# A change to a kernel

A Trainium2 kernel in raw Bass. Each change is traced through the code before it is run; then its result is given, and at the end why.

## The inputs

From the reference program:

~~~python
D_MODEL = 1024
BATCH = 1
SEQ = 512
DEPTH = 1
HEAD_DIM = 64
N_Q_HEADS = D_MODEL // HEAD_DIM
N_KV_HEADS = N_Q_HEADS // 4
D_CONV = D_MODEL
CONV_WIDTH = 3
WINDOW = 128
BLOCK = 128
D_FF = ((8 * D_MODEL // 3 + 127) // 128) * 128
EPS = 1e-6
SPLITS = [D_CONV, D_CONV, D_CONV,
          N_Q_HEADS * HEAD_DIM, N_KV_HEADS * HEAD_DIM, N_KV_HEADS * HEAD_DIM,
          D_MODEL, D_MODEL]
D_IN = sum(SPLITS)
kernel_name = "hybrid_gated_conv_swa_encoder_block"
_drawn_inputs = setup_inputs
def setup_inputs(seed: int = 0) -> dict:
    key = jax.random.key(seed)
    ks = jax.random.split(key, 16)
    nrm = jax.random.normal
    f32 = jnp.float32
    L, D = DEPTH, D_MODEL
    return {
        "x": nrm(ks[0], (BATCH, SEQ, D), f32),
        "c": nrm(ks[1], (BATCH, D), f32),
        "w_ada": nrm(ks[2], (L, D, 6 * D), f32) * (0.5 * D ** -0.5),
        "b_ada": nrm(ks[3], (L, 6 * D), f32) * 0.01,
        "norm1_gain": 1.0 + 0.02 * nrm(ks[4], (L, D), f32),
        "w_in": nrm(ks[5], (L, D, D_IN), f32) * D ** -0.5,
        "conv_w": nrm(ks[6], (L, CONV_WIDTH, D_CONV), f32) * CONV_WIDTH ** -0.5,
        "q_gain": 1.0 + 0.02 * nrm(ks[7], (L, HEAD_DIM), f32),
        "k_gain": 1.0 + 0.02 * nrm(ks[8], (L, HEAD_DIM), f32),
        "sink": 0.5 * nrm(ks[9], (L, N_Q_HEADS), f32),
        "w_o": nrm(ks[10], (L, D, D), f32) * D ** -0.5,
        "norm2_gain": 1.0 + 0.02 * nrm(ks[11], (L, D), f32),
        "w_up": nrm(ks[12], (L, D, 2 * D_FF), f32) * D ** -0.5,
        "ffn_conv_w": nrm(ks[13], (L, CONV_WIDTH, D_FF), f32) * CONV_WIDTH ** -0.5,
        "ffn_conv_b": 0.01 * nrm(ks[14], (L, D_FF), f32),
        "w_down": nrm(ks[15], (L, D_FF, D), f32) * D_FF ** -0.5,
    }
def setup_inputs(seed=0):
    import zlib
    import numpy as np
    out = dict(_drawn_inputs(seed))
    spreads = {}
    factors = {'b_ada': 4.606,
     'norm1_gain': 7.692,
     'q_gain': 200.0,
     'k_gain': 200.0,
     'sink': 8.0,
     'norm2_gain': 64.0,
     'ffn_conv_b': 200.0}
    for name, (base, spread) in spreads.items():
        noise = np.random.default_rng([zlib.crc32(name.encode()), seed]).standard_normal(out[name].shape)
        drawn = base * np.exp(spread * noise) if base else spread * noise
        out[name] = __import__('jax').numpy.asarray(drawn.astype(out[name].dtype))
    for name, factor in factors.items():
        out[name] = (out[name] * factor).astype(out[name].dtype)
    return out
~~~

## The kernel

This version passes the check below. Parts that the changes do not touch are left out, as marked.

~~~python
import concourse.bass as bass
from concourse import mybir
from contextlib import ExitStack
import numpy as np
class Tally:
    def __init__(self, eng, sem):
        self.eng, self.sem, self.n, self.turn = eng, sem, 0, 0
    def enter(self, i, per):
        self.start, self.per, self.turn = self.n, per, i * per
    def leave(self, turns):
        assert self.n - self.start == self.per, (self.n - self.start, self.per)
        self.n, self.turn = self.start + turns * self.per, 0
# ... lines 13 to 18 left out
def encoder_block(nc, x, c, w_ada, b_ada, norm1_gain, w_in, conv_w, q_gain, k_gain, sink, w_o,
# ... lines 20 to 22 left out
    MUL, ADD, SUB, MAX = ALU.mult, ALU.add, ALU.subtract, ALU.max
    P = 128
    S, D = x.shape[1], x.shape[2]
    KT = D // P
    NB = S // P
    HD = q_gain.shape[1]
    H = D // HD
    KV = H // 4
    HG = H // KV
    FF = w_down.shape[1]
    FT = FF // P
    PC = 2 * P
# ... lines 35 to 45 left out
    NM = len(MIX)
    P_MIX = 2
    P_WO = P_MIX + NM * KV
    P_UP = P_WO + D // PC
    P_DOWN = P_UP + 2 * (FF // PC)
    CH = [8, 8, FT - 16]
# ... lines 52 to 57 left out
    HT = KT // 2
    RING = 8
# ... lines 60 to 65 left out
    out_v = out[0].rearrange("(b p) n -> p b n", p=P)
    ctx = ExitStack()
    with ctx:
        def sb(name, shape, dt=fp32, into=ctx):
            return into.enter_context(nc.sbuf_tensor(name, shape, dt))
        def sem(name):
            return ctx.enter_context(nc.semaphore(name))
        h_hi = sb("h_hi", [P, KT, S], f32r)
        h_lo = sb("h_lo", [P, KT, S], f32r)
        xT = sb("xT", [P, KT, S])
        w_raw = sb("w_raw", [P, 2, 8, PC])
        w_hi = sb("w_hi", [P, 2, 2, 8, P], f32r)
        w_lo = sb("w_lo", [P, 2, 2, 8, P], f32r)
# ... lines 79 to 82 left out
        ident = sb("ident", [P, P])
        ones = sb("ones", [P, P])
        sink_b = sb("sink_b", [P, H])
        ndist = sb("ndist", [P, BAND])
        st = sb("st", [P, 8, 16])
        sm = sb("sm", [P, 7, NB, HG])
        a_buf = sb("a_buf", [P, 2, S])
        b_buf = sb("b_buf", [P, 2, S])
        y_buf = sb("y_buf", [P, 2, S])
        pad_f = sb("pad_f", [P, 2 * (S + 2)])
        pad = [pad_f[:, u * (S + 2):(u + 1) * (S + 2)] for u in range(2)]
        start = ExitStack()
        x_nat = sb("x_nat", [P, NB, D], into=start)
        hT = sb("hT", [P, KT, S], into=start)
# ... lines 97 to 101 left out
        merged = sb("merged", [P, KT, S], into=mixer)
        k_st = sb("k_st", [P, 2, KV, S], f32r, into=mixer)
        v_nat = sb("v_nat", [P, NB, KV * HD], into=mixer)
        q_st = sb("q_st", [P, HG, S], f32r, into=mixer)
        v_st = sb("v_st", [P, NB, 2, HD], f32r, into=mixer)
        bias = sb("bias", [P, HG, BAND], into=mixer)
        prob = sb("prob", [P, 2, HG, BAND], into=mixer)
        pt_hi = sb("pt_hi", [P, 2, HG * P], f32r, into=mixer)
        pt_lo = sb("pt_lo", [P, 2, HG * P], f32r, into=mixer)
# ... lines 111 to 113 left out
        k_nat = prob[:, 0, :, :].rearrange("p h j -> p (h j)")[:, 0:NB * KV * HD]
        k_sq = prob[:, 1, :, :].rearrange("p h j -> p (h j)")[:, 0:NB * KV * HD]
        k_T = merged[:, 0:2, :]
        channel = ExitStack()
        g_hi = sb("g_hi", [P, FT, S], f32r, into=channel)
        g_lo = sb("g_lo", [P, FT, S], f32r, into=channel)
        channel.close()
        def hb(k):
            return (a_buf, y_buf)[k % 4 // 2][:, k % 2, :]
        par_rows = w_raw[:, 1, :, :].rearrange("p k n -> p (k n)")
        bank = [ctx.enter_context(nc.psum_tensor(f"bank{i}", [P, S], fp32)) for i in range(8)]
        SC, TB, OB, MB = (2, 3), (4, 5), 6, 7
# ... lines 126 to 131 left out
        out_dma = [sem(f"out_stored{s}") for s in range(2)]
# ... lines 133 to 136 left out
        lo_ready = sem("lo_ready")
        units_done = sem("units_done")
# ... lines 139 to 149 left out
        kn_ready, kt_done, kh_done, kl_done = sem("k_normed"), sem("k_transposed"), sem("k_high"), sem("k_low")
        g_act, g_dve = sem("drained_by_act"), sem("drained_by_dve")
        score_free, t_free, o_free, m_free = sem("score_free"), sem("t_free"), sem("o_free"), sem("m_free")
        mix_free = sem("mix_free")
        q_sq, q_hi, q_lo = sem("q_squared"), sem("q_high"), sem("q_low")
        ssq_done, s_done, t_done, pt_h, pv_done = (sem("q_sums"), sem("scores"), sem("p_transposed"),
                                                   sem("pt_high"), sem("pv"))
# ... lines 157 to 162 stand in the diff
        wo_half, x2_half, sq_half, sum_half = (sem("wo_half"), sem("x2_half"), sem("x2_half_squared"),
                                               sem("x2_half_summed"))
        t2_done, h2_h, h2_ready = sem("h2_scaled"), sem("h2_high"), sem("h2_ready")
        a_free, b_free = sem("act_drained_ffn"), sem("dve_drained_ffn")
        conv_done, f_sq, z_done, f_th = sem("ffn_conv"), sem("ffn_squared"), sem("gelu_arg"), sem("gelu_tanh")
        ffn_tiles = sem("ffn_tiles")
        yt_done = sem("y_transposed")
        act_done, dve_done, pool_done = sem("act_steps"), sem("dve_steps"), sem("pool_steps")
        HS = S // 2
# ... lines 172 to 177 stand in the diff
            return n if i is None else i * per + n
        TS = [[0, 1], [2, 3, 4], [5, 6, 7], [8, 9]]
        NT = 10
        STEPS, STEPS_UP = 36, 8
        block = ctx.enter_context(nc.Block())
        @block.sync
        def _(sp):
            def load(i, per, n, src):
                if n >= 2:
                    sp.wait_ge(lo_ready, at(i, 2 * per, 2 * n - 2))
                sp.dma_start(w_raw[:, n % 2, 0:src.shape[1], :], src).then_inc(w_in_slot[n % 2], 16)
            def parameters():
# ... lines 190 to 197 left out
                sp.dma_start(par_rows[0:3 * FT, P:2 * P],
                             ffn_conv_w[0].rearrange("a (f p) -> (a f) p", p=P)).then_inc(par_in, 16)
                sp.dma_start(par_rows[3 * FT:4 * FT, P:2 * P],
# ... lines 201 to 205 left out
            for n in range(2 * KT):
# ... lines 207 to 210 left out
                elif m >= 0:
# ... lines 212 to 217 left out
                if n == 5:
                    load(None, 0, 0, wi[:, :, COL_K:COL_K + PC])
                if n == 9:
                    sp.wait_ge(par_t, 2)
                    load(None, 0, 1, wi[:, :, COL_V:COL_V + PC])
            with sp.Fori(1, KV + 1) as g1:
                g = g1 - 1
                for n in range(NM):
                    load(g, NM, P_MIX + n, wi[:, :, bass.ds(g1 * PC + (MIX[n] - PC), PC)])
# ... lines 227 to 230 left out
            for n in range(D // PC):
                load(None, 0, P_WO + n, wo[:, :, n * PC:(n + 1) * PC])
            with sp.Fori(1, FF // PC + 1) as j1:
                j = j1 - 1
                for n in range(2):
                    load(j, 2, P_UP + n, wu[:, :, bass.ds(j1 * PC + (n * FF - PC), PC)])
            with sp.Fori(1, 3) as i1:
                i = i1 - 1
                for n in range(6):
                    q, k0 = n // 3, 8 * (n % 3)
                    load(i, 6, P_DOWN + n, wd[:, k0:k0 + CH[n % 3], bass.ds(i1 * (2 * PC) + (q - 2) * PC, PC)])
        @block.gpsimd
        def _(pool):
            steps = Tally(pool, pool_done)
            def low(i, per, n):
                for u in range(2):
                    pool.wait_ge(hi_ready, at(i, 2 * per, 2 * n + u + 1))
                    pool.tensor_tensor(w_lo[:, n % 2, u], w_raw[:, n % 2, :, u * P:(u + 1) * P],
                                       w_hi[:, n % 2, u], SUB).then_inc(lo_ready, 1)
            steps.link(pool.memset(ident[:, :], 0.0))
            pool.affine_select(out=ident[:, :], in_=ident[:, :], compare_op=ALU.not_equal, fill=1.0, base=0,
                               pattern=[[-1, P]], channel_multiplier=1).then_inc(const_done, 1)
            pool.memset(ones[:, :], 1.0).then_inc(const_done, 1)
# ... lines 254 to 261 left out
            for k in range(HT, KT):
# ... lines 263 to 265 left out
            for k in range(1, HT):
                pool.wait_ge(h_h, k + 1)
                pool.wait_ge(h_f, k + 1)
                pool.tensor_tensor(h_lo[:, k, :], hb(k), h_hi[:, k, :], SUB).then_inc(h_lo_pool, 1)
            low(None, 0, 1)
            pool.wait_ge(h_ready, HT + 1)
            for h in range(HG):
                slope = float(np.float32(2.0 ** (-8.0 * (h + 1) / H)))
                pool.tensor_scalar(bias[:, h, :], ndist[:, :], slope, 1.0, MUL, MUL).then_inc(bias_done, 1)
            low(None, 0, 2)
            with pool.Fori(0, KV) as g:
                for n in range(NM):
                    if n == 5:
                        pool.wait_ge(score_free, g * (NB * HG) + (NB * HG + 2))
                    low(g, NM, P_MIX + n + 1)
# ... lines 281 to 289 stand in the diff
                for n in range(2):
                    low(j, 2, P_UP + n + 2)
            for n in range(P_DOWN + 2, P_END):
                low(None, 0, n)
        @block.scalar
        def _(act):
            steps = Tally(act, act_done)
            def high(i, per, n, units=(0, 1)):
                act.wait_ge(w_in_slot[n % 2], at(i, 16 * per // 2, 16 * (n // 2) + 16))
                if n >= 2:
                    act.wait_ge(units_done, at(i, 2 * per, 2 * n - 2))
                for u in units:
                    act.activation(w_hi[:, n % 2, u], w_raw[:, n % 2, :, u * P:(u + 1) * P],
                                   ACT.Copy).then_inc(hi_ready, 1)
# ... lines 304 to 310 stand in the diff
                act.wait_ge(x_in[b], 16)
                act.activation(hT[:, 2 * b:2 * b + 2, :].rearrange("p k n -> p (k n)"), x_nat[:, b, :], ACT.Square,
                               accum_out=st[:, 0, b:b + 1]).then_inc(x_sq, 1)
            roots = 0
            def root(i, per, n, cols, src, dst):
                act.wait_ge(var_ready, at(i, per, n + 1))
                act.activation(st[:, dst, 0:cols], st[:, src, 0:cols], ACT.Sqrt).then_inc(root_ready, 1)
# ... lines 318 to 328 left out
            for k in range(KT):
                act.wait_ge(amp_done, k // HT + 1)
                if k >= HT:
                    act.wait_ge(xr_pool, k - HT + 1)
                act.activation(h_hi[:, k, :], hT[:, k, :], ACT.Identity, bias=mod[:, k:k + 1],
                               scale=amp[:, 0, k:k + 1]).then_inc(h_h, 1)
                if k == HT - 1:
                    high(None, 0, 1)
            act.wait_ge(units_done, 2)
            act.wait_ge(h_ready, HT + 1)
            for b in range(NB):
                act.activation(k_nat[:, b * PC:(b + 1) * PC], bank[b][:, 0:PC], ACT.Copy).then_inc(g_act, 1)
            high(None, 0, 2)
            root(None, 0, 1, NB * KV, 1, 2)
            act.wait_ge(units_done, 4)
            act.activation(v_nat[:, 2, :], bank[6][:, 0:PC], ACT.Copy).then_inc(o_free, 1)
            for j in range(KV):
                act.wait_ge(score_free, j // 2 + 1)
                a = (j % 2) * HD
                for o in range(2):
                    act.activation(k_st[o * HD:(o + 1) * HD, 0, j, :], k_T[a:a + HD, j // 2, :],
                                   ACT.Copy).then_inc(kh_done, 1)
            with act.Fori(0, KV) as g:
                U = 2 * P_MIX
                def unit(n):
                    act.wait_ge(units_done, g * (2 * NM) + (U + n + 1))
                def query(u):
                    unit(u)
                    act.wait_ge(mix_free, g * 2 + 2)
                    act.activation(y_buf[:, u, :], bank[u][:, :], ACT.Copy).then_inc(g_act, 1)
                    act.wait_ge(g_act, g * 8 + (NB + u + 1))
                    for o in range(2):
                        r = slice(o * HD, (o + 1) * HD)
                        act.activation(q_st[r, 2 * u + o, :], y_buf[r, u, :], ACT.Copy).then_inc(q_hi, 1)
# ... lines 363 to 365 left out
                def conv_c(u):
                    unit(2 + u)
                    act.activation(a_buf[:, u, :], bank[u][:, :], ACT.Copy).then_inc(g_act, 1)
                def exps(b):
                    w = BAND if 0 < b < NB - 1 else 2 * P
                    act.wait_ge(shift_ready, g * NB + (b + 1))
                    for h in range(HG):
# ... lines 373 to 379 left out
                def heads_low(b):
                    act.wait_ge(pv_done, g * NB + (b + 1))
                    act.wait_ge(q_lo, g * HG + HG)
                    for o in range(2):
                        act.activation(y_buf[o * HD:(o + 1) * HD, :, b * P:(b + 1) * P],
                                       bank[OB][HD:P, :].rearrange("p (u o q) -> p u o q", u=2, o=2)[:, :, o, :],
                                       ACT.Copy).then_inc(out_low, 1)
                def gate(n):
                    unit(n)
                    if n >= 10:
# ... lines 390 to 395 stand in the diff
                high(g, NM, P_MIX + 2)
                squares(1)
                conv_c(0)
                root(g, 1, 2, NB * HG, 1, 2)
                conv_c(1)
                high(g, NM, P_MIX + 3)
# ... lines 402 to 413 left out
                turned_high(TS[2][2:])
                gate(9)
                high(g, NM, P_MIX + 6)
                heads_low(2)
                turned_high(TS[3])
                gate(10)
# ... lines 420 to 426 stand in the diff
            for n in range(D // PC):
                high(None, 0, P_WO + n + 1)
                for f in (2 * n, 2 * n + 1):
                    if f >= KT - 2:
                        continue
                    if f in (4, 5):
# ... lines 433 to 437 left out
                    act.activation(b_buf[:, f % 2, :], xT[:, f, :],
                                   ACT.Square).then_inc(a_free if f in (2, 3) else x2_sq, 1)
            def square_half(i):
# ... lines 441 to 443 left out
                act.activation(b_buf[:, f % 2, half(c)], xT[:, f, half(c)], ACT.Square).then_inc(sq_half, 1)
            def h2_high(m):
                c, f = m // KT, m % KT
                act.wait_ge(t2_done, m + 1)
                act.activation(h_hi[:, f, half(c)], tb(f)[:, half(c)], ACT.Identity,
# ... lines 449 to 451 left out
            root(None, 0, 2 + KV, 2, 1, 2)
            square_half(3)
            for m in range(2 * KT):
                h2_high(m)
                if m == 1:
                    root(None, 0, 3 + KV, 2, 1, 2)
                if m in (4, 6):
                    high(None, 0, P_UP + 1, (m // 2 - 2,))
            with act.Fori(0, FF // PC) as j:
                U = 2 * P_UP
                for u in range(2):
                    act.wait_ge(units_done, j * 4 + (U + u + 1))
                    act.activation(pad[u][:, 1:S + 1], bank[2 + u][:, :], ACT.Copy).then_inc(a_free, 1)
                high(j, 2, P_UP + 2)
                for u in range(2):
                    act.wait_ge(conv_done, j * 2 + (u + 1))
                    act.activation(b_buf[:, u, :], a_buf[:, u, :], ACT.Square).then_inc(f_sq, 1)
                for u in range(2):
                    act.wait_ge(z_done, j * 2 + (u + 1))
                    act.activation(b_buf[:, u, :], b_buf[:, u, :], ACT.Tanh,
                                   scale=GELU_C * GELU_S).then_inc(f_th, 1)
                high(j, 2, P_UP + 3)
# ... lines 474 to 487 stand in the diff
                if n + 2 < P_END:
                    high(None, 0, n + 2)
                if n == P_DOWN + 4:
                    store(0)
                if n == P_DOWN + 6:
                    store(1)
                if n == P_DOWN + 10:
# ... lines 495 to 501 stand in the diff
                pe.matmul(dst, w_h, rhs_hi, start=first, stop=False)
                pe.matmul(dst, w_h, rhs_lo, start=False, stop=False)
                return pe.matmul(dst, w_l, rhs_hi, start=False, stop=last)
            pe.wait_ge(const_done, 1)
            pe.wait_ge(c_in, 16)
            pe.transpose(bank[5][:, 0:KT], par_rows[0:KT, 0:P], ident[0:KT, 0:KT]).then_inc(c_t, 1)
            for b in range(NB):
                pe.wait_ge(x_in[b], 16)
            for m in range(KT):
                if m >= 4:
                    pe.wait_ge(xt_out, m - 3)
                for b in range(NB):
                    mm = pe.transpose(bank[m % 4][:, b * P:(b + 1) * P], x_nat[:, b, m * P:(m + 1) * P], ident[:, :])
                mm.then_inc(xt_done, 1)
                if m == 3:
                    pe.wait_ge(const_done, 2)
                    pe.wait_ge(xd_done, NB)
                    pe.matmul(bank[4][:, :], ones[:, :], y_buf[:, 1, :], start=True, stop=True).then_inc(xr_done, 1)
            def ada_product(n):
                pe.wait_ge(ada0_in[n % RING], 16 * (n // RING) + 16)
                for s in range(2):
                    mm = pe.matmul(bank[6 + s][:, :], c_b[:, :], ada0[:, n % RING, s, :], start=True, stop=True)
                mm.then_inc(pe_ada, 1)
            def mod_turn(a):
                pe.wait_ge(gemv_done, sum(n < (a + 1) * KT for n in DVE_ADA))
                pe.wait_ge(r_copy, 1)
                for s in range(2):
                    for f in range(HT):
                        mm = pe.transpose(bank[4 + s][:, f * P:(f + 1) * P], acc0[:, a, s, f * P:(f + 1) * P],
                                          ident[:, :])
                    mm.then_inc(mod_done, 1)
            pe.wait_ge(par_in, 16 * 10)
            for t, n in enumerate((ROWS1, ROWS2)):
                pe.transpose(bank[5][:, (t + 1) * P:(t + 1) * P + n], par_rows[0:n, t * P:(t + 1) * P],
                             ident[0:n, 0:n]).then_inc(par_t, 1)
            def token_major(n, ks, bs=range(NB)):
                for k in ks:
                    if 1 <= k < HT:
                        pe.wait_ge(h_lo_pool, k)
                    else:
                        pe.wait_ge(h_ready, max(k - HT + 2, 1))
                    for b in bs:
                        dst = bank[4 * n + b][:, 0:PC].rearrange("p (u n) -> p u n", u=2)
                        t = slice(b * P, (b + 1) * P)
                        mm = three(dst, h_hi[:, k, t], h_lo[:, k, t], w_hi[:, n, :, k, :], w_lo[:, n, :, k, :],
                                   k == 0, k == KT - 1)
                        if k == KT - 1 and (n, b) in ((0, 2), (0, 3), (1, 3), (1, 1)):
                            mm.then_inc(units_done, 1)
# ... lines 550 to 553 left out
            pe.wait_ge(lo_ready, 2)
            token_major(0, range(HT))
            pe.wait_ge(lo_ready, 4)
            pe.wait_ge(mod_read, 1)
            pe.wait_ge(gemv_done, KT + 1)
            token_major(1, range(HT), (2, 3))
            mod_turn(1)
            token_major(0, range(HT, KT))
            token_major(1, range(HT, KT), (2, 3))
            token_major(1, range(KT), (0, 1))
            pe.wait_ge(kn_ready, 1)
            for f in range(2):
                for b in range(NB):
                    mm = pe.transpose(bank[SC[f]][:, b * P:(b + 1) * P],
                                      k_nat[:, b * PC + f * P:b * PC + (f + 1) * P], ident[:, :])
                mm.then_inc(kt_done, 1)
            with pe.Fori(0, KV) as g:
                def unit_waits(n):
                    pe.wait_ge(lo_ready, g * (2 * NM) + (2 * P_MIX + n + 1))
                    if n in (6, 7, 8, 9):
                        pe.wait_ge(g_dve, g * 4 + (n - 5))
                    else:
                        pe.wait_ge(g_act, g * 8 + {0: 3, 1: 4, 2: 5, 3: 6, 4: 7, 5: 8, 10: 9, 11: 10}[n])
                def unit_half(n, a):
                    s, u = (n // 2) % 2, n % 2
                    for k in range(4 * a, 4 * a + 4):
                        mm = three(bank[u][:, :], w_hi[:, s, u, k, :], w_lo[:, s, u, k, :],
                                   h_hi[:, k, :], h_lo[:, k, :], k == 0, k == KT - 1)
                    if a:
                        mm.then_inc(units_done, 1)
                def query_turn(u):
                    pe.wait_ge(g_act, g * 8 + (NB + u + 1))
                    pe.wait_ge(t_free, g * NT + 2)
                    for b in range(NB):
                        mm = pe.transpose(bank[TB[u]][:, b * P:(b + 1) * P], y_buf[:, u, b * P:(b + 1) * P],
                                          ident[:, :])
                    mm.then_inc(ssq_done, 1)
                def scores(b, hs):
                    j0, j1 = max(b - 1, 0) * P, min(b + 2, NB) * P
                    for h in hs:
                        pe.wait_ge(q_lo, g * HG + (h + 1))
                        pe.wait_ge(score_free, g * (NB * HG) + (b * HG + h + 1))
                        dst = bank[SC[h % 2]][:, 0:j1 - j0]
                        for p in range(2):
                            mm = pe.matmul(dst, q_st[:, h, b * P:(b + 1) * P],
                                           k_st[:, p, bass.ds(g, 1), j0:j1].rearrange("p a n -> p (a n)"),
                                           start=(p == 0), stop=(p == 1))
                        mm.then_inc(s_done, 1)
                def turn(b, i):
                    t = TS[b][i]
                    pe.wait_ge(p_ready, g * (NB * HG) + (b * HG + HG))
                    pe.wait_ge(t_free, g * NT + (t + 1))
                    for h in range(HG):
                        mm = pe.transpose(bank[TB[t % 2]][:, h * P:(h + 1) * P],
                                          prob[:, b % 2, h, i * P:(i + 1) * P], ident[:, :])
                    mm.then_inc(t_done, 1)
                def values(b, i):
# ... lines 611 to 616 left out
                    last = i == len(TS[b]) - 1
                    hi_lo = (bank[OB][:, :], v_st[:, kb], pt_hi[:, t % 2, :])
                    hi = (bank[OB][0:HD, :], v_st[:, kb, 0, :], pt_lo[:, t % 2, :])
                    for n, args in enumerate((hi, hi_lo) if last else (hi_lo, hi)):
                        mm = pe.matmul(*args, start=(i == 0 and n == 0), stop=(last and n == 1))
                    if last:
                        mm.then_inc(pv_done, 1)
                def ada_turn(a):
                    pe.wait_ge(gemv_done, g * KT + (G0 + KT))
                    pe.wait_ge(m_free, g * 2 + (a + 1))
                    for f in range(HT):
                        mm = pe.transpose(bank[MB][:, f * P:(f + 1) * P],
                                          acc[:, (a * HT + f) * P:(a * HT + f + 1) * P], ident[:, :])
                    mm.then_inc(mod_done, 1)
                SCORE_SLOT, TURN_SLOT = (6, 9, 13, 16), (11, 14, 18, 21)
                for slot in range(4 * NM):
# ... lines 633 to 646 left out
                    for b in range(NB):
                        if slot == SCORE_SLOT[b]:
                            scores(b, (0, 1))
                        if slot == SCORE_SLOT[b] + 1:
                            scores(b, (2, 3))
                    if slot in (13, 17):
                        ada_turn((slot - 13) // 4)
# ... lines 654 to 684 stand in the diff
                    mm = pe.transpose(bank[6 + c][:, b * P:(b + 1) * P],
                                      y_buf[:, 0, c * HS + b * P:c * HS + (b + 1) * P], ident[:, :])
                mm.then_inc(ss_done, 1)
            def spread(c):
                pe.wait_ge(diag_done, 2 * c + 2)
                pe.matmul(bank[1 - c][:, 0:HS], ones[:, :], y_buf[:, 1, half(c)], start=True,
                          stop=True).then_inc(r_done, 1)
            for i, (c, f, dst) in enumerate(WO_HALVES):
                if c == 1:
# ... lines 694 to 700 stand in the diff
            spread(0)
            sum_turn(1)
            pe.wait_ge(a_free, 2)
            pe.wait_ge(lo_ready, 2 * P_UP + 2)
            for c in range(2):
# ... lines 706 to 743 stand in the diff
            def rsqrt(i, per, n, cols, ss, scale, dst, fold=1.0):
                variance(cols, ss, scale)
                from_root(i, per, n, cols, dst, fold)
            def variance(cols, ss, scale):
                dve.tensor_scalar(st[:, 1, 0:cols], ss, scale, EPS, MUL, ADD).then_inc(var_ready, 1)
            def from_root(i, per, n, cols, dst, fold=1.0):
                v, s, r, t = (st[:, m, 0:cols] for m in (1, 2, 3, 4))
                dve.wait_ge(root_ready, at(i, per, n + 1))
# ... lines 752 to 754 left out
                steps.link(dve.scalar_tensor_tensor(dst, t, 1.5 * fold, r, ADD, MUL))
            for u in range(2):
                dve.memset(pad_f[:, u * (S + 2):(u + 1) * (S + 2)], 0.0).then_inc(mix_free, 1)
            dve.wait_ge(const_done, 3)
            steps.link(dve.tensor_scalar(a_buf[:, 0, 0:BAND], ndist[:, :], -1.0, None, MUL))
            dve.tensor_tensor(ndist[:, :], ndist[:, :], a_buf[:, 0, 0:BAND], ALU.min).then_inc(dist_done, 1)
# ... lines 761 to 763 left out
            dve.tensor_scalar(c_b[:, :], ones[:, :], c_act[:, 0, 0:1], 1.0 / P, MUL, MUL).then_inc(cb_done, 1)
            dve.wait_ge(x_sq, NB)
            rsqrt(None, 0, 0, NB, st[:, 0, 0:NB], 1.0 / D, st[:, 5, 0:NB])
            for b in range(NB):
                dve.tensor_scalar(y_buf[:, 1, b * P:(b + 1) * P], ident[:, :], st[:, 5, b:b + 1], None,
                                  MUL).then_inc(xd_done, 1)
            def gemv0(n):
# ... lines 771 to 775 left out
                elif n - 1 in PE_ADA:
# ... lines 777 to 790 left out
            def mods(a):
                for s in range(2):
                    dve.wait_ge(mod_done, 2 * a + s + 1)
                    steps.inc(dve.tensor_reduce(mod[:, s * KT + a * HT:s * KT + (a + 1) * HT],
                                                bank[4 + s][:, :].rearrange("p (f n) -> p f n", n=P), AX.X, ADD))
                dve.wait_ge(dve_done, steps.n)
                m2, b2 = (t.rearrange("p (s k) -> p s k", s=2)[:, :, a * HT:(a + 1) * HT]
# ... lines 798 to 800 left out
                dve.scalar_tensor_tensor(amp[:, 0, a * HT:(a + 1) * HT], mod[:, KT + a * HT:KT + (a + 1) * HT], 1.0,
                                         par[:, PA_G1 + a * HT:PA_G1 + (a + 1) * HT], ADD, MUL).then_inc(amp_done, 1)
# ... lines 803 to 811 left out
            def h_low(k):
                dve.wait_ge(h_f, k + 1)
                dve.wait_ge(h_h, k + 1)
                dve.tensor_tensor(h_lo[:, k, :], hb(k), h_hi[:, k, :], SUB).then_inc(h_ready, 1)
            for n in range(KT):
                gemv0(n)
                if 2 <= n < HT + 2:
                    normed(n - 2)
            mods(0)
            for k in range(HT):
# ... lines 822 to 832 left out
            dve.wait_ge(g_act, NB)
# ... lines 834 to 836 left out
            dve.tensor_tensor(k_nat.rearrange("p (a d) -> p a d", d=HD), k_nat.rearrange("p (a d) -> p a d", d=HD),
                              st[:, 6, :].unsqueeze(2).to_broadcast([P, NB * KV, HD]), MUL).then_inc(kn_ready, 1)
            dve.wait_ge(units_done, 4)
            for b, done in ((0, t_free), (1, t_free), (3, m_free)):
                dve.tensor_copy(v_nat[:, b, :], bank[4 + b][:, 0:PC]).then_inc(done, 1)
# ... lines 842 to 846 left out
            for j in range(KV):
                a = (j % 2) * HD
                dve.wait_ge(kh_done, 2 * j + 2)
                for o in range(2):
                    dve.tensor_tensor(k_st[o * HD:(o + 1) * HD, 1, j, :], k_T[a:a + HD, j // 2, :],
                                      k_st[a:a + HD, 0, j, :], SUB).then_inc(kl_done, 1)
# ... lines 853 to 855 left out
            dve.wait_ge(kl_done, 2 * KV)
            dve.wait_ge(sink_in, 16)
            with dve.Fori(0, KV) as g:
# ... lines 859 to 868 left out
                def stage_values():
                    v = v_nat[:, :, bass.ds(g * HD, HD)]
                    steps.link(dve.tensor_scalar(v_st[:, :, 0, :], v, 1.0, None, MUL))
                    dve.tensor_tensor(v_st[:, :, 1, :], v, v_st[:, :, 0, :], SUB).then_inc(v_staged, 1)
                def query_low(u):
                    dve.wait_ge(q_hi, g * HG + (2 * u + 2))
                    for o in range(2):
                        r, w = slice(o * HD, (o + 1) * HD), slice((1 - o) * HD, (2 - o) * HD)
                        dve.tensor_tensor(q_st[w, 2 * u + o, :], y_buf[r, u, :], q_st[r, 2 * u + o, :],
                                          SUB).then_inc(q_lo, 1)
# ... lines 879 to 889 left out
                def take(b, hs):
                    w = P * len(TS[b])
                    c0 = P if b == 0 else 0
                    for h in hs:
                        dve.wait_ge(s_done, g * (NB * HG) + (b * HG + h + 1))
                        if b == 0 and h == 0:
                            dve.wait_ge(bias_done, g + HG)
                        dve.scalar_tensor_tensor(prob[:, b % 2, h, 0:w], bank[SC[h % 2]][:, 0:w], sm[:, 6, b, h:h + 1],
                                                 bias[:, h, c0:c0 + w], MUL, ADD).then_inc(score_free, 1)
                def shift(b):
                    w = P * len(TS[b])
                    dve.wait_ge(score_free, g * (NB * HG) + (b * HG + HG + 2))
# ... lines 902 to 906 left out
                def normalise(b):
                    w = P * len(TS[b])
                    dve.wait_ge(exp_done, g * (NB * (HG + 1)) + (b + 1) * (HG + 1))
# ... lines 910 to 914 left out
                def turned_low(ts):
                    for t in ts:
                        dve.wait_ge(pt_h, g * NT + (t + 1))
                        dve.tensor_tensor(pt_lo[:, t % 2, :], bank[TB[t % 2]][:, :], pt_hi[:, t % 2, :],
                                          SUB).then_inc(t_free, 1)
                def heads_out(b):
                    dve.wait_ge(out_low, g * (2 * NB) + (2 * b + 2))
                    for o in range(2):
                        dst = y_buf[o * HD:(o + 1) * HD, :, b * P:(b + 1) * P]
                        dve.tensor_tensor(dst, bank[OB][0:HD, :].rearrange("p (u o q) -> p u o q", u=2, o=2)[:, :, o, :],
                                          dst, ADD).then_inc(o_free, 1)
                def conv_in(u):
                    dve.wait_ge(units_done, g * (2 * NM) + (2 * P_MIX + 4 + u + 1))
                    dve.wait_ge(g_act, g * 8 + (NB + 3 + u))
                    dve.tensor_tensor(pad[u][:, 1:S + 1], bank[u][:, :], a_buf[:, u, :], MUL).then_inc(g_dve, 1)
                def taps(u):
# ... lines 931 to 933 left out
                    steps.link(dve.tensor_scalar(a_buf[:, u, :], pad[u][:, 0:S], w(0), None, MUL))
                    for tap in (1, 2):
                        steps.link(dve.scalar_tensor_tensor(a_buf[:, u, :], pad[u][:, tap:tap + S], w(tap),
                                                            a_buf[:, u, :], MUL, ADD))
                def conv_out(u):
                    dve.wait_ge(units_done, g * (2 * NM) + (2 * P_MIX + 6 + u + 1))
                    dve.scalar_tensor_tensor(a_buf[:, u, :], bank[u][:, :], 0.5, a_buf[:, u, :],
                                             MUL, MUL).then_inc(g_dve, 1)
                def gate_a(u):
                    dve.wait_ge(g_dve, g * 4 + (u + 3))
                    dve.wait_ge(g_act, g * 8 + (NB + 5 + u))
                    dve.scalar_tensor_tensor(a_buf[:, u, :], b_buf[:, u, :], 1.0, a_buf[:, u, :],
                                             ADD, MUL).then_inc(ma_done, 1)
                def merge(u):
                    dve.wait_ge(g_act, g * 8 + (NB + 7 + u))
                    dve.wait_ge(ma_done, g * 2 + (u + 1))
                    steps.link(dve.scalar_tensor_tensor(b_buf[:, u, :], b_buf[:, u, :], 1.0, y_buf[:, u, :], ADD, MUL))
                    dve.scalar_tensor_tensor(merged[:, bass.ds(g * 2 + u, 1), :].rearrange("p a n -> p (a n)"),
                                             b_buf[:, u, :], 0.5, a_buf[:, u, :], MUL, ADD).then_inc(mix_free, 1)
# ... lines 953 to 1003 left out
                steps.link(dve.tensor_tensor(mod[:, bass.ds(g * KT + 2 * KT, KT)], st[:, 7, 0:KT],
                                             par[:, bass.ds(g * KT + (PA_B + 2 * KT), KT)], ADD))
                dve.wait_ge(o_free, g * (2 * NB) + (2 * NB + 1))
                merge(0)
                merge(1)
                steps.leave(KV)
# ... lines 1010 to 1016 stand in the diff
                    dve.wait_ge(units_done, 2 * P_WO + f + 1)
                    dve.scalar_tensor_tensor(xT[:, f, :], bank[f][:, :], mod[:, 2 * KT + f:2 * KT + f + 1],
                                             xT[:, f, :], MUL, ADD).then_inc(b_free if f in (4, 5) else x2_done, 1)
                if f >= 1:
                    g_ = f - 1
                    if g_ in (2, 3):
                        dve.wait_ge(a_free, g_ - 1)
                    else:
                        dve.wait_ge(x2_sq, g_ + 1 if g_ < 2 else g_ - 1)
                    square_add(dve, g_, sum_done, y_buf, b_buf, ADD)
            def residual_half(i):
# ... lines 1028 to 1030 left out
                else:
                    dve.wait_ge(units_done, 2 * P_WO + f + 1)
                dve.scalar_tensor_tensor(xT[:, f, half(c)], bank[src][:, half(c)], mod[:, 2 * KT + f:2 * KT + f + 1],
                                         xT[:, f, half(c)], MUL, ADD).then_inc(x2_half, 1)
            def sum_of(i):
# ... lines 1036 to 1041 left out
                dve.tensor_tensor(y_buf[:, 0, half(c)], y_buf[:, 0, half(c)], b_buf[:, f % 2, half(c)],
                                  ADD).then_inc(sum_half, 1)
            def factors(c):
                dve.wait_ge(ss_done, c + 1)
                steps.link(dve.tensor_reduce(st[:, 0, 0:2], bank[6 + c][:, 0:HS].rearrange("p (b n) -> p b n", n=P),
                                             AX.X, ADD))
                variance(2, st[:, 0, 0:2], 1.0 / D)
            def diagonal(c):
                from_root(None, 0, 2 + KV + c, 2, st[:, 5, 0:2])
                for b in range(2):
                    t = c * HS + b * P
                    dve.tensor_scalar(y_buf[:, 1, t:t + P], ident[:, :], st[:, 5, b:b + 1], None,
                                      MUL).then_inc(diag_done, 1)
            def h2_scaled(m):
# ... lines 1056 to 1059 left out
                dve.scalar_tensor_tensor(tb(f)[:, half(c)], xT[:, f, half(c)], amp[:, 1, f:f + 1],
                                         bank[1 - c][:, 0:HS], MUL, MUL).then_inc(t2_done, 1)
            def h2_low(m):
                c, f = m // KT, m % KT
                dve.wait_ge(h2_h, m + 1)
                dve.scalar_tensor_tensor(h_lo[:, f, half(c)], tb(f)[:, half(c)],
                                         mod[:, 3 * KT + f:3 * KT + f + 1], h_hi[:, f, half(c)],
                                         ADD, SUB).then_inc(h2_ready, 1)
# ... lines 1068 to 1087 left out
            with dve.Fori(0, FF // PC) as j:
                steps.enter(j, STEPS_UP)
                for u in range(2):
                    def w(row):
                        return par[:, bass.ds(j * 2 + (row + u), 1)]
                    dve.wait_ge(a_free, j * 2 + (2 + u + 1))
                    steps.link(dve.tensor_scalar(a_buf[:, u, :], pad[u][:, 0:S], w(PA_FW), w(PA_FB), MUL, ADD))
                    steps.link(dve.scalar_tensor_tensor(a_buf[:, u, :], pad[u][:, 1:S + 1], w(PA_FW + FT),
                                                        a_buf[:, u, :], MUL, ADD))
                    dve.scalar_tensor_tensor(a_buf[:, u, :], pad[u][:, 2:S + 2], w(PA_FW + 2 * FT), a_buf[:, u, :],
# ... lines 1098 to 1105 left out
                for u in range(2):
                    dve.wait_ge(units_done, j * 4 + (2 * P_UP + 2 + u + 1))
                    dve.scalar_tensor_tensor(y_buf[:, u, :], bank[4 + u][:, :], 0.5, y_buf[:, u, :],
                                             MUL, MUL).then_inc(b_free, 1)
                for u in range(2):
                    hi = g_hi[:, bass.ds(j * 2 + u, 1), :].rearrange("p a n -> p (a n)")
                    lo = g_lo[:, bass.ds(j * 2 + u, 1), :].rearrange("p a n -> p (a n)")
                    dve.wait_ge(b_free, j * 2 + (2 + u + 1))
                    steps.link(dve.tensor_scalar(hi, y_buf[:, u, :], 1.0, None, MUL))
                    dve.tensor_tensor(lo, y_buf[:, u, :], hi, SUB).then_inc(ffn_tiles, 1)
                steps.leave(FF // PC)
            with dve.Fori(0, 2) as i:
                for q in range(2):
                    for u in range(2):
                        f = 2 * q + u
                        dve.wait_ge(units_done, i * 12 + (2 * P_DOWN + 6 * q + 4 + u + 1))
                        dve.scalar_tensor_tensor((a_buf, y_buf)[q][:, u, :], bank[2 * q + u][:, :],
                                                 mod[:, bass.ds(i * 4 + (5 * KT + f), 1)],
                                                 xT[:, bass.ds(i * 4 + f, 1), :].rearrange("p a n -> p (a n)"),
                                                 MUL, ADD).then_inc(ffn_tiles, 1)
# ... lines 1126 to 1136 left out
def kernel(**inputs):
# ... lines 1138 to 1143 left out
    for name in _INS:
        a = _np.ascontiguousarray(inputs[name])
        arrays[f"in_{name}_dram"] = a
        args.append(nc.dram_tensor(f"in_{name}_dram", a.shape, _mybir.dt.from_np(a.dtype), kind="ExternalInput").ap())
# ... lines 1148 to 1152 left out
~~~

## The check

Each version is built for the chip and then run in the instruction-level simulator with its race detector on. The run must end, and the outputs must be finite and agree with the reference within bounds. A version can fail by a data race, a semaphore race, a deadlock, NaN or inf, wrong values, a read of memory that it has not written, or a refusal by the build. The simulator fills memory that was never written with NaN and refuses most reads of bytes that still belong to an earlier tile.

## Change 1, to the kernel above

~~~diff
--- before.py
+++ after.py
@@ -157,6 +157,7 @@
         v_staged, shift_ready, exp_done, p_ready = sem("v_staged"), sem("shift_ready"), sem("exp_done"), sem("p_ready")
         ma_done = sem("branch_a_gated")
         out_low = sem("outputs_of_low_values")
+        m_hi_pool = sem("merged_high_by_pool")
         m_hi, m_lo, m_lo_dve = sem("merged_high"), sem("merged_low"), sem("merged_low_last")
         x2_done, x2_sq, sum_done, ss_done, diag_done, r_done = (sem("x2"), sem("x2_squared"), sem("x2_summed"),
                                                                 sem("norm2_sums"), sem("diag"), sem("rstd_spread"))
@@ -172,6 +173,10 @@
         WO_HALVES = [(0, 6, 6), (0, 7, 7), (1, 6, 4), (1, 7, 5)]
         def half(c):
             return slice(c * HS, (c + 1) * HS)
+        def wo_parts(k):
+            if k < HT:
+                return k_st[:, 0, k, :], k_st[:, 1, k, :]
+            return h_hi[:, k, :], h_lo[:, k, :]
         def tb(f):
             return (a_buf, b_buf)[f % 4 // 2][:, f % 2, :]
         def at(i, per, n):
@@ -281,9 +286,16 @@
                     if n == 5:
                         pool.tensor_scalar(bias[:, :, :], bias[:, :, :], 2.0 ** (-8 * HG // H), 1.0,
                                            MUL, MUL).then_inc(bias_done, 1)
+            pool.wait_ge(s_done, KV * NB * HG)
             for k in range(KT - 2):
-                pool.wait_ge(m_hi, k + 1)
-                pool.tensor_tensor(h_lo[:, k, :], merged[:, k, :], h_hi[:, k, :], SUB).then_inc(m_lo, 1)
+                hi, lo = wo_parts(k)
+                if k < HT:
+                    pool.wait_ge(mix_free, k + 3)
+                    pool.tensor_scalar(hi, merged[:, k, :], 1.0, 1.0, MUL, MUL).then_inc(m_hi_pool, 1)
+                    pool.wait_ge(m_hi_pool, k + 1)
+                else:
+                    pool.wait_ge(m_hi, k - HT + 1)
+                pool.tensor_tensor(lo, merged[:, k, :], hi, SUB).then_inc(m_lo, 1)
             for n in range(P_WO + 1, P_UP + 2):
                 low(None, 0, n)
             with pool.Fori(0, FF // PC) as j:
@@ -304,7 +316,7 @@
             act.wait_ge(c_t, 1)
             act.activation(c_act[:, 1, :], bank[5][:, 0:KT], ACT.Tanh, scale=0.5).then_inc(c_th, 1)
             def table_of_roots():
-                act.activation(st[:, 7, 0:1], ones[:, 0:1], ACT.Sqrt)
+                act.activation(st[:, 5, 15:16], ones[:, 0:1], ACT.Sqrt)
             act.wait_ge(const_done, 2)
             table_of_roots()
             for b in range(NB):
@@ -390,6 +402,7 @@
                         act.wait_ge(ma_done, g * 2 + (n - 9))
                     act.activation(b_buf[:, n % 2, :], bank[n % 2][:, :], ACT.Tanh, scale=0.5).then_inc(g_act, 1)
                 high(g, NM, P_MIX + 1)
+                table_of_roots()
                 query(0)
                 squares(0)
                 query(1)
@@ -420,7 +433,7 @@
                 heads_low(3)
                 gate(11)
             act.wait_ge(units_done, 2 * P_WO)
-            for k in range(KT):
+            for k in range(HT, KT):
                 act.wait_ge(mix_free, k + 3)
                 act.activation(h_hi[:, k, :], merged[:, k, :], ACT.Copy).then_inc(m_hi, 1)
             table_of_roots()
@@ -474,14 +487,15 @@
             def store(q):
                 stage = stages[q % 2]
                 if q >= 2:
-                    act.wait_ge(out_dma[q % 2], 16)
+                    act.wait_ge(out_dma[q % 2], 32)
                 for u in range(2):
                     act.wait_ge(yt_done, 2 * q + u + 1)
                     act.activation(stage[:, :, u * P:(u + 1) * P],
                                    bank[4 + 2 * (q % 2) + u][:, :].rearrange("p (b n) -> p b n", b=NB),
                                    ACT.Copy).then_inc(a_free, 1)
-                act.wait_ge(a_free, 2 + 2 * FF // PC + 2 * q + 2)
-                act.dma_start(out_v[:, :, q * PC:(q + 1) * PC], stage).then_inc(out_dma[q % 2], 16)
+                    act.wait_ge(a_free, 2 + 2 * FF // PC + 2 * q + u + 1)
+                    act.dma_start(out_v[:, :, q * PC + u * P:q * PC + (u + 1) * P],
+                                  stage[:, :, u * P:(u + 1) * P]).then_inc(out_dma[q % 2], 16)
             stages = [b_buf[:, :, :].rearrange("p u s -> p (u s)").rearrange("p (b n) -> p b n", b=NB),
                       pad_f[:, 0:2 * S].rearrange("p (b n) -> p b n", b=NB)]
             for n in range(P_DOWN, P_END):
@@ -495,7 +509,7 @@
                     store(2)
             store(3)
             for s in range(2):
-                act.wait_ge(out_dma[s], 32)
+                act.wait_ge(out_dma[s], 64)
         @block.tensor
         def _(pe):
             def three(dst, w_h, w_l, rhs_hi, rhs_lo, first, last):
@@ -654,31 +668,33 @@
                     if slot % 2 == 0:
                         unit_waits(slot // 2)
                     unit_half(slot // 2, slot % 2)
-            def tile_k(n, u, k, dst, rhs, k_off, first, last):
-                return three(bank[dst][:, :], w_hi[:, n % 2, u, k, :], w_lo[:, n % 2, u, k, :],
-                             rhs[0][:, k_off + k, :], rhs[1][:, k_off + k, :], first, last)
-            def arriving(i, per, n, banks, rhs, arrival):
-                pe.wait_ge(lo_ready, at(i, 2 * per, 2 * n + 2))
-                for k in range(KT):
-                    pe.wait_ge(*arrival(k))
-                    for u in range(2):
-                        mm = tile_k(n, u, k, banks[u], rhs, 0, k == 0, k == KT - 1)
-                        if k == KT - 1:
-                            mm.then_inc(units_done, 1)
-            def pair(i, per, n, banks, rhs, kn=8, k_off=0, first=True, last=True):
+            def tile_k(n, u, k, dst, rhs, k_off, first, last, t=slice(0, S)):
+                hi, lo = rhs(k_off + k)
+                return three(bank[dst][:, t], w_hi[:, n % 2, u, k, :], w_lo[:, n % 2, u, k, :],
+                             hi[:, t], lo[:, t], first, last)
+            def h_parts(k):
+                return h_hi[:, k, :], h_lo[:, k, :]
+            def g_parts(k):
+                return g_hi[:, k, :], g_lo[:, k, :]
+            def pair(i, per, n, banks, rhs, kn=8, k_off=0, first=True, last=True, between=None):
                 for u in range(2):
                     pe.wait_ge(lo_ready, at(i, 2 * per, 2 * n + u + 1))
                     for k in range(kn):
                         mm = tile_k(n, u, k, banks[u], rhs, k_off, first and k == 0, last and k == kn - 1)
+                        if between and (u, k) == (1, 1):
+                            between()
                     mm.then_inc(units_done, 1)
-            arriving(None, 0, P_WO, (0, 1), (h_hi, h_lo),
-                     lambda k: (m_lo, k + 1) if k < KT - 2 else (m_lo_dve, k + 3 - KT))
+            pe.wait_ge(g_act, NB + 8 * KV)
+            pe.wait_ge(lo_ready, 2 * P_WO + 2)
+            for k in range(KT):
+                pe.wait_ge(*((m_lo, k + 1) if k < KT - 2 else (m_lo_dve, k + 3 - KT)))
+                for u in range(2):
+                    mm = tile_k(P_WO, u, k, u, wo_parts, 0, k == 0, k == KT - 1)
+                    if k == KT - 1:
+                        mm.then_inc(units_done, 1)
             pe.wait_ge(m_free, 2 * KV + 1)
             for n in range(1, D // PC - 1):
-                pair(None, 0, P_WO + n, (2 * n, 2 * n + 1), (h_hi, h_lo))
-            def tile_half(n, u, k, dst, c, first, last):
-                return three(bank[dst][:, half(c)], w_hi[:, n % 2, u, k, :], w_lo[:, n % 2, u, k, :],
-                             h_hi[:, k, half(c)], h_lo[:, k, half(c)], first, last)
+                pair(None, 0, P_WO + n, (2 * n, 2 * n + 1), wo_parts)
             def sum_turn(c):
                 pe.wait_ge(sum_half, 2 * c + 2)
                 for b in range(2):
@@ -694,7 +710,7 @@
                     pe.wait_ge(b_free, 2)
                 pe.wait_ge(lo_ready, 2 * P_WO + f + 1)
                 for k in range(KT):
-                    mm = tile_half(P_WO + f // 2, f % 2, k, dst, c, k == 0, k == KT - 1)
+                    mm = tile_k(P_WO + f // 2, f % 2, k, dst, wo_parts, 0, k == 0, k == KT - 1, half(c))
                 mm.then_inc(units_done if c else wo_half, 1)
                 if i == 2:
                     sum_turn(0)
@@ -706,38 +722,42 @@
                 for k in range(KT):
                     pe.wait_ge(h2_ready, c * KT + k + 1)
                     for u in range(2):
-                        mm = tile_half(P_UP, u, k, 2 + u, c, k == 0, k == KT - 1)
+                        mm = tile_k(P_UP, u, k, 2 + u, h_parts, 0, k == 0, k == KT - 1, half(c))
                         if c == 1 and k == KT - 1:
                             mm.then_inc(units_done, 1)
                     if c == 0 and k == 4:
                         spread(1)
             with pe.Fori(0, FF // PC - 1) as j:
                 pe.wait_ge(b_free, j * 2 + 2)
-                pair(j, 2, P_UP + 1, (4, 5), (h_hi, h_lo))
+                pair(j, 2, P_UP + 1, (4, 5), h_parts)
                 pe.wait_ge(a_free, j * 2 + 4)
-                pair(j, 2, P_UP + 2, (2, 3), (h_hi, h_lo))
+                pair(j, 2, P_UP + 2, (2, 3), h_parts)
             pe.wait_ge(b_free, 2 * (FF // PC))
-            pair(None, 0, P_DOWN - 1, (4, 5), (h_hi, h_lo))
+            pair(None, 0, P_DOWN - 1, (4, 5), h_parts)
             with pe.Fori(0, 2) as i:
-                def turn_out(q):
-                    for u in range(2):
-                        pe.wait_ge(ffn_tiles, i * 4 + (FT + 2 * q + u + 1))
-                        pe.wait_ge(a_free, i * 4 + (2 + FT - 2 + 2 * q))
-                        for b in range(NB):
-                            mm = pe.transpose(bank[4 + 2 * q + u][:, b * P:(b + 1) * P],
-                                              (a_buf, y_buf)[q][:, u, b * P:(b + 1) * P], ident[:, :])
-                        mm.then_inc(yt_done, 1)
+                def turn_out(q, u):
+                    pe.wait_ge(ffn_tiles, i * 4 + (FT + 2 * q + u + 1))
+                    pe.wait_ge(a_free, i * 4 + (2 + FT - 2 + 2 * q))
+                    for b in range(NB):
+                        mm = pe.transpose(bank[4 + 2 * q + u][:, b * P:(b + 1) * P],
+                                          (a_buf, y_buf)[q][:, u, b * P:(b + 1) * P], ident[:, :])
+                    mm.then_inc(yt_done, 1)
                 for q in range(2):
                     for cc in range(3):
                         if cc == 0:
                             pe.wait_ge(ffn_tiles, i * 4 + (FT - 2 + 2 * q))
                         if cc == 2:
                             pe.wait_ge(ffn_tiles, FT)
-                        pair(i, 6, P_DOWN + 3 * q + cc, (2 * q, 2 * q + 1), (g_hi, g_lo), kn=CH[cc], k_off=8 * cc,
-                             first=cc == 0, last=cc == 2)
-                        if q == 1 and cc == 0:
-                            turn_out(0)
-                turn_out(1)
+                        between = None
+                        if cc == 2:
+                            def between(q=q):
+                                turn_out(q, 0)
+                        elif (q, cc) == (1, 0):
+                            def between():
+                                turn_out(0, 1)
+                        pair(i, 6, P_DOWN + 3 * q + cc, (2 * q, 2 * q + 1), g_parts, kn=CH[cc], k_off=8 * cc,
+                             first=cc == 0, last=cc == 2, between=between)
+                turn_out(1, 1)
         @block.vector
         def _(dve):
             steps = Tally(dve, dve_done)
@@ -1010,7 +1030,7 @@
             steps.link(dve.scalar_tensor_tensor(amp[:, 1, :], mod[:, 4 * KT:5 * KT], 1.0, par[:, PA_G2:PA_G2 + KT],
                                                 ADD, MUL))
             for k in range(KT - 2, KT):
-                dve.wait_ge(m_hi, k + 1)
+                dve.wait_ge(m_hi, k - HT + 1)
                 dve.tensor_tensor(h_lo[:, k, :], merged[:, k, :], h_hi[:, k, :], SUB).then_inc(m_lo_dve, 1)
             for f in range(KT - 1):
                 if f < KT - 2:
~~~

### Trace

1. Hunks in order.
 - New semaphore `m_hi_pool`.
 - `wo_parts(k)`: `k_st[:, 0/1, k, :]` for k < HT, else `h_hi`/`h_lo`.
 - Pool: waits `s_done`, makes high and low parts of merged tiles 0..3 in `k_st`, and low parts of 4, 5 in `h_lo`.
 - `table_of_roots` writes `st[:, 5, 15:16]` and is also called in ACT's mixer loop.
 - ACT's `m_hi` loop covers only k = 4..7.
 - `store` issues one DMA per u; `out_dma` waits become 32 and 64.
 - PE: `tile_k` takes parts and a slice, `arriving` and `tile_half` go, a `g_act` wait comes, and `turn_out(q, u)` runs inside `pair` through `between`.
 - DVE: the `m_hi` wait becomes k - HT + 1.

2. Constants: KT = 8, HT = 4, NB = 4, HG = 4, KV = 4, FT = 22, PC = 256. The mix units run 0..11, so NM = 6, P_WO = 26, P_UP = 30 and P_DOWN = 52. CH = [8, 8, 6].

3. Is `k_st` free when Pool writes it? Its shape is [P, 2, KV, S], so k = 0..3 fits. `scores` reads it, with one `s_done` per (b, h): 16 per g, 64 in total. Pool waits `KV * NB * HG` = 64. The Trainium skill's TensorE page says matmuls start and complete in program order, so the 64th increment covers every read. The older writes by ACT and DVE lie behind `dve.wait_ge(kl_done, 2 * KV)` and the later `q_lo` that PE awaited.

4. Is `merged[:, k, :]` ready? `mix_free` gets 2 from the pad memsets, then one per merge in order g*2+u. Tile 0 is complete at 3 and tile 3 at 6, which is k + 3. DVE may still be writing tiles 6 and 7 meanwhile, which are other bytes.

5. Pool's read of its own output crosses instructions. `pool.wait_ge(m_hi_pool, k + 1)` sits between them: k=0 waits 1, k=3 waits 4. Operands: SBUF only, an f32r output as for `w_lo`, and immediates 1.0, 1.0 with MUL, MUL as in the `bias` instruction. The low part subtracts the rounded high part, so the split still sums to merged. All 128 partitions are written.

6. Tiles 4..7: ACT waits `units_done` 52, so every mixer read of `h_hi` is complete, then `mix_free` 7..10, giving `m_hi` 1..4. Pool waits 1 and 2 for k = 4, 5. DVE waits 3 and 4 for k = 6, 7. `m_lo` totals 6 and `m_lo_dve` 2. PE waits `m_lo` 1..6 and then `m_lo_dve` 1, 2. The counts agree. Any further waiter on `m_hi` would be in omitted lines; none is printed.

7. What did removing ACT from the chain for k = 0 take away? Formerly `m_lo` 1 implied that ACT had passed `gate(11)`, so banks 0 and 1 were drained. Now Pool can raise it while ACT still reads bank 1. The new `pe.wait_ge(g_act, NB + 8 * KV)` asks for 36. Per g, ACT adds 2 queries, 2 conv_c and gates 8..11, which is 8; with 4 from `k_nat` the last gate gives exactly 36. DVE's reads of banks 0, 1 are behind `g_dve` in `unit_waits`. The bank hazard is closed.

8. Banks 2..5 for the following pairs: PE has by then waited `m_lo_dve` 2, which DVE issues after its loop and after `m_hi` 4. That covers both ACT and DVE, so the removed `arriving` leaves nothing open. - Bank 7 keeps its `m_free` wait.

9. Weights: PE waits `lo_ready` 54. Pool's `low(g, NM, P_MIX + n + 1)` at g=3, n=5 is pass 26, which gives 54 before Pool stops at `s_done`. Scores of b=3 in g=3 are at slots 16, 17 and need nothing from Pool after that. No cycle forms. `low(27)` follows m_lo 6 as before.

10. Who overwrites `k_st` or `h_hi` after output projection starts? `g_hi`/`g_lo` share the mixer area; DVE writes them only after `units_done` of P_UP passes, which PE issues after projection. `h2_high` needs `t2_done`, built on `bank[1 - c]` from `spread`; `spread(0)` stands after the WO_HALVES loop. Feed-forward uses `h_parts`, all 8 tiles of which are rewritten by `h2_high`/`h2_low`.

11. `table_of_roots` in the loop: the old target `st[:, 7, 0:1]` would meet DVE's read of `st[:, 7, 0:KT]`. The new one is row 5, column 15. Printed uses of row 5 are columns 0:NB and 0:2. Root rows are 1..4 and the k factors are row 6. The q factors land in omitted lines, though `take` reads them from `sm[:, 6, ...]`. No printed access touches the new byte range, and only the write itself uses it.

12. `between` at (u, k) = (1, 1), cc = 2: kn = 6, so it fires once. For i=0, q=0, `turn_out(0, 0)` waits `ffn_tiles` 23. DVE gives it after `units_done` 109, PE's increment for u=0 of pass 54, issued before u=1 begins. No deadlock. Bank 1's group is open while bank 4 is written; for q=1 it is banks 3 and 6, and for (1, 0) it is 3 and 5. The PSUM page has `first_mm` clear only the bank containing the output, so the open sum survives. `mm` in `turn_out` is local, so `pair`'s increment attaches to its own matmul.

13. `yt_done` order: (0,0), (0,1), (1,0), (1,1), which is 1..4, then 5..8 for i=1. This matches `2 * q + u + 1` in `store`. Bank reuse at i=1: `a_free` 26 for q=0 and 28 for q=1. ACT reaches 24 before the stores and adds 2 per store, so 26 and 28 mean stores 0 and 1 are drained.

14. Can ACT and PE block each other? `store(0)` follows `high(58)`, which waits `units_done` 114; it needs yt 2 from pass 55. `store(1)` follows `high(60)`, waiting 118 (pass 58), with yt 4 after pass 57. PE's turn in pass 60 needs a_free 26 from `store(0)`, already behind. `store(2)` needs yt 6 from pass 61: tile 28 comes from `units_done` 122, in pass 60. Pass 63's turn needs tile 29 (units 127) and a_free 28. All are reachable.

15. Does DVE overwrite a_buf at i=1 before its turn reads it? It waits `units_done` 121, incremented by PE after both q=0 turns. For y_buf it is 127, after `turn_out(1, 1)`. Ordered.

16. Stores: `a_free` 24+2q+u+1 precedes each DMA. For q=0 two DMAs give 32 on out_dma[0]. `store(2)` waits 32, the full count of everything issued then, so the shared-semaphore warning of the DMA page does not bite. The end waits 64. The second half's ACT write covers columns P:2P of each block, disjoint from what the first DMA reads.

17. Weighing: no fault appears in the printed lines. The riskiest access is PE's early start into banks 0 and 1 from `k_st`, closed by `pe.wait_ge(g_act, NB + 8 * KV)` and `pool.wait_ge(s_done, KV * NB * HG)`. What remains is an omitted use of `st[:, 5, 15]` or `m_hi`. The forecast is a pass.

Verdict before the run: it passes the check (chance of passing: 88 in 100).

### Result

The version passed the check.

## Why change 1 passed

A near version failed with a data race:

~~~text
RaceCondition: Single-core race (core 0)
WRITE(st) without proper synchronization with prior op READ(st) which is DVE instruction #188, but this WRITE is only synchronized with DVE instructions through #185.
Prior Instruction I-3595 : DVE TensorTensor out=[dt.float32@mod_set:R[DVE_tmp_3604][[48, 128], [1, 8]]] in=[dt.float32@st_set+112:[[128, 128], [1, 8]], dt.float32@par_set:R[DVE_tmp_3600][[186, 128], [1, 8]]] op=AluOpType.add  update:S[dve_steps]++1
Current Instruction I-650 : ACT Activation out=[dt.float32@st_set+112:[[128, 128], [1, 1]]] in=[dt.float32@ones_set:[[128, 128], [1, 1]], 0, 1, 0] func=ActivationFunctionType.Sqrt 
~~~

From that version to this one:

~~~diff
--- before.py
+++ after.py
@@ -317,5 +317,5 @@
             act.activation(c_act[:, 1, :], bank[5][:, 0:KT], ACT.Tanh, scale=0.5).then_inc(c_th, 1)
             def table_of_roots():
-                act.activation(st[:, 7, 0:1], ones[:, 0:1], ACT.Sqrt)
+                act.activation(st[:, 5, 15:16], ones[:, 0:1], ACT.Sqrt)
             act.wait_ge(const_done, 2)
             table_of_roots()
~~~

The change adds `table_of_roots()` to ACT's mixer loop, directly after `high(g, NM, P_MIX + 1)` and before `query(0)`. Its Sqrt writes a scratch word of `st`. The first wait that ties ACT to the end of DVE's previous iteration is `act.wait_ge(mix_free, g * 2 + 2)` inside `query`, which comes after the call.

With the old target `st[:, 7, 0:1]`, the write could overtake DVE's read of `st[:, 7, 0:KT]`, the add into `mod`. The near version's message shows this. The `st` offset is +112 = 7 * 16, the read covers 8 words, and the Sqrt writes 1 word there. The write is synchronized through DVE #185 only, while the read is #188. The message names no iteration; likely the read belongs to one trip and the write to the next.

This version writes `st[:, 5, 15:16]`, word 95. Printed uses of row 5 are columns `0:NB` and `0:2`, so no printed access meets it. The calls outside the loop were safe at row 7: the start-up call precedes ACT's squares, whose `x_sq` DVE waits for before its loop, and the late one follows `mix_free` 10, which DVE gives after its last read of the row. The rule comes from the message.

On a chip. No chip run of this version is shown, and a pass in the simulator leaves that open.

The trace in hindsight. The forecast was right. Step 11 decided it: it named the old target's clash with `st[:, 7, 0:KT]` and checked row 5, which is the fault of the near run. It did not say why nothing orders the pair, namely that the call stands before the `mix_free` wait. Step 17 ranked the early start in banks 0 and 1 as riskiest; the near run's fault lay at step 11's write. Recounted and right: `g_act` 36, `lo_ready` 54, `m_hi` 4, `ffn_tiles` 23 from units 109, `a_free` 26 and 28. Step 10's shared mixer area and step 11's q factors rested on left-out lines. The pass settles, for the simulator, the doubts over unseen uses of word 95 and of `m_hi`.

To carry over. When a dummy instruction that writes scratch is added inside a loop, list every access to that word, the previous trip's last ones and the dummy's own earlier write included, and check whether a wait ahead of the new write covers them; a word used by nothing else leaves only the dummy's own writes to check.
